# A change to a kernel

A Trainium2 kernel in raw Bass. Each change is traced through the code before it is run; then its result is given, and at the end why.

## The inputs

From the reference program:

~~~python
D_MODEL = 1024
BATCH = 1
SEQ = 512
DEPTH = 1
GRID_W = 64
CTX_LEN = 256
N_MIXERS = 2
RMS_EPS = 1e-6
HG_HEADS = 8
HG_KDIM = D_MODEL // HG_HEADS
HG_VDIM = D_MODEL // HG_HEADS
HG_CHUNK = 64
N_HG = (DEPTH + N_MIXERS - 1) // N_MIXERS
S5_GROUP = 16
S5_GROUPS = D_MODEL // S5_GROUP
S5_STATE = 64
S5_EIG_MAX = -1e-4
S5_DT_MIN = 1e-3
S5_DT_MAX = 1e-1
N_S5 = DEPTH // N_MIXERS
N_EXPERTS = 32
TOP_K = 4
D_FF = D_MODEL
SWIGLU_ALPHA = 1.702
SWIGLU_LIMIT = 7.0
MOE_BLOCK = 128
kernel_name = "hybrid_hgrn2_s5_moe_prefix_dit"
F32 = jnp.float32
_drawn_inputs = setup_inputs
def setup_inputs(seed: int = 0) -> dict:
    key = jax.random.key(seed)
    keys = iter(jax.random.split(key, 40))
    def normal(shape, scale):
        return jax.random.normal(next(keys), shape, F32) * scale
    def gain(shape):
        return 1.0 + normal(shape, 0.02)
    d, g, p, gc = D_MODEL, S5_GROUPS, S5_STATE, S5_GROUP
    n_idx = jnp.arange(p, dtype=F32)
    return {
        "x": normal((BATCH, SEQ, d), 1.0),
        "c": normal((BATCH, d), 1.0),
        "ctx": normal((BATCH, CTX_LEN, d), 1.0),
        "c_ctx": normal((d,), 1.0),
        "mod_w": normal((DEPTH, d, 6 * d), d ** -0.5),
        "mod_b": normal((DEPTH, 6 * d), 0.02),
        "norm1_g": gain((DEPTH, d)),
        "norm2_g": gain((DEPTH, d)),
        "hg_w_in": normal((N_HG, d, 5 * d), d ** -0.5),
        "hg_lb_logits": normal((N_HG + 1, 2, d), 0.1),
        "hg_norm_g": gain((N_HG, d)),
        "hg_w_out": normal((N_HG, d, d), d ** -0.5),
        "s5_a_re": -0.5 + normal((N_S5, 2, g, p), 0.01),
        "s5_a_im": math.pi * n_idx + normal((N_S5, 2, g, p), 0.01),
        "s5_log_dt": jax.random.uniform(next(keys), (N_S5, 2, g), F32, math.log(S5_DT_MIN), math.log(S5_DT_MAX)),
        "s5_b_re": normal((N_S5, g, p, gc), (2 * gc) ** -0.5),
        "s5_b_im": normal((N_S5, g, p, gc), (2 * gc) ** -0.5),
        "s5_c_re": normal((N_S5, 2, g, gc, p), p ** -0.5),
        "s5_c_im": normal((N_S5, 2, g, gc, p), p ** -0.5),
        "s5_d": normal((N_S5, d), 1.0),
        "s5_w_glu": normal((N_S5, d, 2 * d), d ** -0.5),
        "s5_b_glu": normal((N_S5, 2 * d), 0.02),
        "router_w": normal((DEPTH, d, N_EXPERTS), d ** -0.5),
        "router_b": normal((DEPTH, N_EXPERTS), 0.01),
        "moe_w1": normal((DEPTH, N_EXPERTS, d, 2 * D_FF), d ** -0.5),
        "moe_b1": normal((DEPTH, N_EXPERTS, 2 * D_FF), 0.02),
        "moe_w2": normal((DEPTH, N_EXPERTS, D_FF, d), D_FF ** -0.5),
        "moe_b2": normal((DEPTH, N_EXPERTS, d), 0.02),
        "final_g": gain((d,)),
    }
def setup_inputs(seed=0):
    import zlib
    import numpy as np
    out = dict(_drawn_inputs(seed))
    spreads = {}
    factors = {'ctx': 3.467,
     'hg_lb_logits': 5.943,
     'router_b': 2.955,
     'moe_b1': 6.654,
     'moe_b2': 8.0,
     'final_g': 2.726}
    for name, (base, spread) in spreads.items():
        noise = np.random.default_rng([zlib.crc32(name.encode()), seed]).standard_normal(out[name].shape)
        drawn = base * np.exp(spread * noise) if base else spread * noise
        out[name] = jnp.asarray(drawn.astype(out[name].dtype))
    for name, factor in factors.items():
        out[name] = (out[name] * factor).astype(out[name].dtype)
    return out
~~~

## The kernel

This version passes the check below. Parts that the changes do not touch are left out, as marked.

~~~python
import numpy as np
import concourse.bass as bass
from concourse import mybir
from contextlib import ExitStack
F32 = mybir.dt.float32
BF16 = mybir.dt.bfloat16
I32 = mybir.dt.int32
U32 = mybir.dt.uint32
F32R = mybir.dt.float32r
ALU = mybir.AluOpType
ACT = mybir.ActivationFunctionType
AX_X = mybir.AxisListType.X
P = 128
D = 1024
DK = D // P
LAT, CTX = 512, 256
TOK = LAT + CTX
LT, CT, TT = LAT // P, CTX // P, TOK // P
CH = 64
NCH = LAT // CH
E, TOPK = 32, 4
# ... lines 22 to 32 left out
SIG_MAX = float(1.0 / (1.0 + np.exp(-ALPHA * LIMIT)))
# ... lines 34 to 38 left out
H = DK
class Steps:
    def __init__(self, engine, sem):
        self.engine, self.sem, self.count, self.base = engine, sem, 0, 0
    def mark(self, ins):
        ins.then_inc(self.sem, 1)
        self.count += 1
        return self.count
    def wait(self, count=None):
        self.engine.wait_ge(self.sem, self.base + (self.count if count is None else count))
    def link(self, ins):
        self.mark(ins)
        self.wait()
def build(nc, x, c, ctx_in, c_ctx, mod_c, mod_w, mod_b, norm1_g, norm2_g, hg_w_in, hg_lb_logits, hg_norm_g,
# ... lines 53 to 59 left out
    with ExitStack() as stack:
# ... lines 61 to 70 left out
        ring_t = sb("ring_t", [P, 4096])
# ... lines 72 to 82 left out
        sgk = [take(TOK) for _ in range(2)]
        bc = [take(TOK) for _ in range(2)]
        ko = [take(TOK) for _ in range(2)]
        qe = [take(LAT) for _ in range(2)]
        ke = [take(LAT) for _ in range(2)]
        qs, sgq, sgg = (take(LAT) for _ in range(3))
        assert at[0] <= 8192
        at[0] = 8192
        lfq = [take(TOK) for _ in range(2)]
        gs = take(LAT)
        pm = [take(LAT).rearrange("p (a t) -> p a t", a=LT) for _ in range(2)]
        st = [take(NCH * P).rearrange("p (c v) -> p c v", c=NCH) for _ in range(2)]
        koT = [take(TOK).rearrange("p (i k) -> p i k", i=TT) for _ in range(2)]
# ... lines 96 to 119 left out
        ident = sb("ident", [P, P])
        ones = sb("ones", [P, P])
# ... lines 122 to 136 left out
        sh2_col, G2_col, eye4 = cols[:, 0:DK], cols[:, DK:2 * DK], cols[:, 32:32 + E]
        late = arena[:, 23552:24576]
        sh2_wide = late.rearrange("p (k t) -> p k t", k=DK)
        lgT = late[:, 0:LAT]
        def hT(i, half):
            if i == LT - 1:
                return rows2[:, half * 512:half * 512 + 512].rearrange("p (k t) -> p k t", k=4)
            return ogT[:, 4 * half:4 * half + 4, i * P:(i + 1) * P]
        at2 = [0]
        def rtake(n):
            at2[0] += n
            return ring_t[:, at2[0] - n:at2[0]]
        lg = rtake(LT * E).rearrange("p (i e) -> p i e", i=LT)
        v8 = rtake(LT * 8).rearrange("p (i e) -> p i e", i=LT)
        i8 = rtake(LT * 8).rearrange("p (i e) -> p i e", i=LT).bitcast(U32)
        i8f = rtake(LT * 8).rearrange("p (i e) -> p i e", i=LT)
        oh, ohd = (late[:, n * 512:n * 512 + 512].rearrange("p (i k e) -> p i k e", i=LT, k=TOPK) for n in range(2))
        msk = rtake(LT * E).rearrange("p (i e) -> p i e", i=LT)
        io_e = rtake(E)
        wexp, wd = (rtake(LT * E).rearrange("p (i e) -> p i e", i=LT) for _ in range(2))
        nmax = rtake(LT)
        pt0, pt1 = (rtake(LT * P // 2).bitcast(BF16).rearrange("p (i s) -> p i s", i=LT) for _ in range(2))
        es = rtake(LT)
        cntc, nbc = (rtake(1) for _ in range(2))
        thr, over = rtake(LAT // G), rtake(LAT // G)
        io_c, past = rtake(NBT), rtake(NBT)
# ... lines 163 to 169 stand in the diff
        by_rank = rtake(2)[0:E]
        def half(n):
            return rtake(n // 2)[0:E].bitcast(BF16)
        nb16, idb16 = half(P), half(P)
        stb16 = nb16
        nr16, gt16, rt16 = half(E), half(E), half(E)
        ind16 = half(NBT)
        assert at2[0] <= 2 * D
        kw16 = sb("kw16", [P, LT, 4, E + 1], BF16)
        kf = sb("kf", [P, LT * TOPK])
        idx_f = sb("idx_f", [P, 9])
        q_col = sb("q_col", [P, 1])
        tok_n = [sb(f"tok_n{i}", [P, 1], U32) for i in range(2)]
        row_n = [sb(f"row_n{i}", [P, 1], U32) for i in range(2)]
        row_s = [sb(f"row_s{i}", [P, 1], U32) for i in range(2)]
        w_n = [sb(f"w_n{i}", [P, 1]) for i in range(2)]
        w_s = [sb(f"w_s{i}", [P, 1]) for i in range(2)]
        bef = sb("bef", [P, NBT])
        ed_t = bef[0:E, 0:E]
        tab_e = sb("tab_e", [1, NBT], I32)
        tab_words = nc.alloc_sbuf_tensor_at("tab_words", [1, 2 * NBT + 2], I32, offset=place["res"] + 4 * NW)
        tab_ld = tab_words[:, 2:2 * NBT + 2].rearrange("p (b w) -> p b w", w=2)
        tab_nf = past[0:1]
        tab_nn = sb("tab_nn", [1, 2])
        tab_n = sb("tab_n", [1, 2], I32)
        slot_io = sb("slot_io", [P, P])
# ... lines 196 to 212 left out
        def at_place(name, base, offset, n):
            return nc.alloc_sbuf_tensor_at(name, [P, n], F32R, offset=place[base] + 4 * offset)
        aT_hi, aT_lo = at_place("aT_hi", "aT_t", 0, DK * LAT), at_place("aT_lo", "x_sb", 0, DK * LAT)
        a_tmp = ogT
        aTc_hi = at_place("aTc_hi", "aT_t", DK * LAT, DK * CTX)
        aTc_lo = [at_place(f"aTc_lo{k}", "bias3", k * CTX, CTX) for k in range(6)] \
            + [at_place("aTc_lo6", "pt", 0, CTX), at_place("aTc_lo7", "kw16", 0, CTX)]
        wv_hi, wv_lo = at_place("wv_hi", "arena", 0, DK * D), at_place("wv_lo", "arena", DK * D, DK * D)
        wh_hi = [at_place(f"wh_hi{s}", "arena", 16384 + s * 2 * D, D) for s in range(4)]
        wh_lo = [at_place(f"wh_lo{s}", "arena", 16384 + s * 2 * D + D, D) for s in range(4)]
        def mv(n):
            return rows2[:, n * NW:(n + 1) * NW]
        XT, sig, act_a, aT2 = [mv(0), mv(3)], mv(1), mv(2), mv(4)
        xg = [mv(5), mv(6)]
        y_sb = [mv(7), nc.alloc_sbuf_tensor_at("y_sb1", [P, NW], F32, offset=place["res"])[:, :]]
        ygat = arena[:, 0:16384].rearrange("p (i k n) -> p i k n", i=LT, k=TOPK)
        hx = arena[:, 16384:20480].rearrange("p (i n) -> p i n", i=LT)
        g2_row, fin_row = arena[:, 20480:21504], arena[:, 21504:22528]
        sq_out, b2_x = arena[:, 22528:23552], arena[:, 23552:24576]
        wd4 = ogT[:, 0, :].rearrange("p (i q e) -> p i q e", i=LT, q=QT)
        wdT = ogT[:, 1, :]
        ps = [stack.enter_context(nc.psum_tensor(f"ps{i}", [P, 512], F32)) for i in range(8)]
        def w1_slot(par, pos):
            return w1a[:, pos, :] if par == 0 else big_b[:, B1_AT[pos], :]
        def w2_slot(par, m, a):
            return w2a[:, 2 * m + a, :] if par == 0 else big_b[:, B2_AT[m], a * D:(a + 1) * D]
        names = """lbx_ok lbe_ok dve_gla dve_ew fin_s ld_vec ld_x ld_ctx ld_rw ld_mb consts pool_s dve_s act_s
        vecs_ps cols_ok c_sig csil_ok mod_ps mod_ok stdev_ok xn_ok xT_ps xc_ps aT_lat_ok aT_ctx_ok
        v_ps v_ev_a v_ev_d ah_ok al_ok wvh_ok wvl_ok whh_ok whl_ok gm_ok
        zc_ps zf_ps zb_ps q_ps g_ps a_ps b_ps o_ps oT_ps
# ... lines 243 to 249 stand in the diff
        ld_a1 = [sem(f"ld_a1_{k}") for k in range(DK)]
        ld_a2 = [sem(f"ld_a2_{k}") for k in range(4)]
        ld_wh = [sem(f"ld_wh{s}") for s in range(4)]
        sec_done = [S["zf_ps"], S["zb_ps"], S["q_ps"], S["g_ps"]]
        ld_mod = [sem(f"ld_mod{s}") for s in range(2)]
        ld_wout = [sem(f"ld_wout{n}") for n in range(2)]
        ROWS_IN = 32 + 16 * (LT + QT + 2)
        gath = [*ld_wh, *ld_mod, *ld_wout]
        GATHERED = [16 * H + 16] * 4 + [16 * DK + 16] * 2 + [32] * 2
        ld_w1 = [ld_a1, [sem(f"ld_b1_{k}") for k in range(DK)]]
        ld_w2 = [ld_a2, [sem(f"ld_b2_{k}") for k in range(4)]]
        ld_xg = [sem(f"ld_xg{i}") for i in range(2)]
        y_st = [sem(f"y_st{i}") for i in range(2)]
        v_tile = (*range(CT, TT), *range(CT))
        frow = [S["frow_st"], S["frow_st1"]]
        V_BANK = (0, 1, 2, 3, 4, 5, 0, 1, 2, 3, 4, 5)
        V_AFTER = (0, 0, 0, 0, 0, 0, 0, 1, 2, 3, 4, 5)
        YO_BANK = (1, 3, 0, 2, 4, 7, 5, 6)
        YO_ORDER = (0, 4, 1, 5, 2, 3, 6, 7)
        HT_ORDER = ((0, 0), (0, 1), (1, 0), (1, 1), (2, 0), (2, 1), (3, 0), (3, 1))
        HT_BANK = ((1, 4), (1, 4), (0, 4), (2, 1))
        def added(j):
            return YO_ORDER.index(j) + 1
        def turned(i, half):
            return HT_ORDER.index((i, half)) + 1
# ... lines 275 to 281 left out
        def _(sp):
# ... lines 283 to 345 left out
            for row, to in ((1, sh2_col), (2, G2_col)):
                sp.dma_start(to, mrows[row].rearrange("(k p) -> p k", p=P),
# ... lines 348 to 351 left out
            for row, to in enumerate((g1_row, sh2_row, G2_row)):
                sp.dma_start(to, mrows[row].partition_broadcast(P)).then_inc(S["ld_mrow"], 16)
# ... lines 354 to 358 left out
            for part in range(3):
                sp.dma_start(b_raw[part * E:(part + 1) * E, :], moe_b1).then_inc(S["ld_br"], 16)
# ... lines 361 to 363 left out
            def load_w2(par, e, k):
                to = w2a[:, 2 * k:2 * k + 2, :] if par == 0 else \
                    big_b[:, B2_AT[k], :].rearrange("p (a n) -> p a n", a=2)
                sp.dma_start(to, moe_w2[bass.ds(e * FF + 2 * k * P, 2 * P), :].rearrange("(a p) n -> p a n", p=P)
# ... lines 368 to 400 left out
            sp.wait_ge(S["tab_ok"], 1)
            n_pairs = sp.value_load(tab_n[0:1, 0:1], min_val=1, max_val=NPAIR_MAX)
            with sp.Fori(0, n_pairs) as i:
                _, words = nc.values_load_multi_w_load_instructions(
                    tab_words[0:1, bass.ds(i * 4 + 4, 6)], engines=[mybir.EngineType.SP], min_val=0, max_val=E - 1,
                    skip_runtime_bounds_check_because="experts are clamped to E - 1 and marks are 0 or 1 where written")
                for par in range(2):
                    e_next, new_next = words[2 * par:2 * par + 2]
                    e_over, new_over = words[2 * par + 2:2 * par + 4]
                    def over_w1(first, last):
                        with sp.If(new_over):
                            for pos in range(first, last):
                                sp.wait_ge(S["w1_used"], i * (2 * W1C) + (par * W1C + pos + 1))
                                load_w1(par, e_over, pos)
                        with sp.Else():
                            for pos in range(first, last):
                                sp.wait_ge(S["w1_used"], i * (2 * W1C) + (par * W1C + pos + 1))
                                sp.sem_inc(ld_w1[par][pos], 16)
# ... lines 419 to 423 left out
                    with sp.Else():
                        for k in range(W2C):
                            sp.wait_ge(S["w2_used"], i * (2 * W2C) + (par * W2C + k + 1))
                            sp.sem_inc(ld_w2[1 - par][k], 16)
# ... lines 428 to 446 left out
        def _(pool):
            me = Steps(pool, S["pool_s"])
            me.mark(pool.memset(ones[:, :], 1.0))
            me.mark(pool.memset(ident[:, :], 0.0))
# ... lines 451 to 454 left out
            pool.affine_select(out=ident[:, :], in_=ident[:, :], compare_op=ALU.not_equal, fill=1.0, base=0,
                               pattern=[[-1, P]], channel_multiplier=1).then_inc(S["consts"], 1)
            pool.affine_select(out=tri[:, :], in_=ones[:, :], compare_op=ALU.is_gt, fill=0.0, base=0,
# ... lines 458 to 464 left out
            for half in range(2):
                r = slice(half * CH, (half + 1) * CH)
                me.link(pool.affine_select(out=mkf[r, 0], in_=mkf[r, 0], compare_op=ALU.is_ge, fill=0.0, base=0,
                                           pattern=[[0, LT], [1, CH]], channel_multiplier=-1))
                me.link(pool.affine_select(out=mkf[r, 1], in_=mkf[r, 1], compare_op=ALU.is_ge, fill=0.0, base=0,
# ... lines 470 to 472 left out
            for n, rank in enumerate(ORDER):
                me.mark(pool.memset(seq[:, n:n + 1], float(rank)))
            me.mark(pool.memset(none[:, :], 0.0))
            me.wait()
            pool.tensor_copy(ident16[:, :], ident[0:E, 0:E]).then_inc(S["consts"], 1)
# ... lines 478 to 480 left out
            for part in range(1, 3):
                r = slice(part * E, (part + 1) * E)
                for _ in range(part):
                    me.link(pool.tensor_tensor(b_raw[r], b_raw[r], bias3[r, :], ALU.subtract))
                    me.link(pool.tensor_copy(bias3[r, :], b_raw[r]))
            pool.sem_inc(S["bias_ok"], 1)
            pool.wait_ge(S["yo_ps"], 6)
            pool.iota(io_e, pattern=[[1, E]], base=0, channel_multiplier=0,
                      allow_small_or_imprecise_dtypes=True).then_inc(S["consts"], 1)
            pool.iota(io_c.rearrange("p (b s) -> p b s", s=2), pattern=[[1, NBT // 2], [4 * E, 2]], base=0,
                      channel_multiplier=0, allow_small_or_imprecise_dtypes=True).then_inc(S["consts"], 1)
            pool.iota(slot_io[:, :].rearrange("p (q t) -> p q t", q=QT), pattern=[[0, QT], [1, G]], base=1,
                      channel_multiplier=0, allow_small_or_imprecise_dtypes=True).then_inc(S["consts"], 1)
            pool.iota(thr, pattern=[[G, LAT // G]], base=0, channel_multiplier=0,
                      allow_small_or_imprecise_dtypes=True).then_inc(S["consts"], 1)
            pool.iota(kf[:, :].rearrange("p (i k) -> p i k", i=LT), pattern=[[0, LT], [TOPK * LAT, TOPK]],
                      base=TOPK * LAT, channel_multiplier=0,
                      allow_small_or_imprecise_dtypes=True).then_inc(S["consts"], 1)
            for part in range(3):
                pool.wait_ge(S["consts"], 10 + part)
                pool.iota(pmod[part * E:(part + 1) * E, :], pattern=[[0, 1]], base=0, channel_multiplier=1,
                          allow_small_or_imprecise_dtypes=True).then_inc(S["consts"], 1)
            pool.wait_ge(S["consts"], 13)
            pool.iota(kb_row, pattern=[[-1, E]], base=0, channel_multiplier=0,
                      allow_small_or_imprecise_dtypes=True).then_inc(S["consts"], 1)
            pool.wait_ge(S["consts"], 14)
            me.mark(pool.iota(kb_col, pattern=[[0, 1]], base=0, channel_multiplier=-1,
                              allow_small_or_imprecise_dtypes=True))
            me.mark(pool.iota(io_one, pattern=[[1, E]], base=-E, channel_multiplier=0,
# ... lines 510 to 516 stand in the diff
            me.link(pool.memset(kb_col[0:1], 2 * FAR))
            me.mark(pool.memset(kw16[:, :, :, E:E + 1], 0.0))
            me.mark(pool.memset(dm_all[:, :, E:E + 1], -1.0))
            for q in range(QT):
                me.link(pool.memset(q_col[q * G:(q + 1) * G, :], float(q)))
            me.mark(pool.memset(ids[:, :, :], 0.0))
            me.wait()
            pool.iota(ids[:, :, 0:1], pattern=[[0, LT], [0, 1]], base=0, channel_multiplier=QT,
                      allow_small_or_imprecise_dtypes=True).then_inc(S["consts"], 1)
            pool.iota(ids[:, :, 1:2], pattern=[[QT * P, LT], [0, 1]], base=0, channel_multiplier=0,
                      allow_small_or_imprecise_dtypes=True).then_inc(S["consts"], 1)
            pool.wait_ge(S["consts"], N_CONST)
            pool.wait_ge(S["mrow_st"], 16)
            for i in range(2):
                me.mark(pool.memset(xg[i], 0.0))
                me.mark(pool.memset(y_sb[i], 0.0))
                me.mark(pool.memset(row_s[i][:, :], int(FAR)))
            me.wait()
            def gather(par):
                pool.indirect_dma_start(out=xg[par], out_offset=None, in_=fquarters,
                                        in_offset=bass.IndirectOffsetOnAxis(ap=tok_n[par][:, :], axis=0),
                                        bounds_check=LAT * QT - 1, oob_is_err=False).then_inc(ld_xg[par], 16)
            def scatter(par):
                pool.indirect_dma_start(out=yquarters,
                                        out_offset=bass.IndirectOffsetOnAxis(ap=row_s[par][:, :], axis=0),
                                        in_=y_sb[par], in_offset=None, bounds_check=TOPK * LAT * QT - 1,
# ... lines 543 to 551 left out
            pool.wait_ge(S["tab_ok"], 1)
            n_pairs = pool.value_load(tab_n[0:1, 0:1], min_val=1, max_val=NPAIR_MAX)
            with pool.Fori(0, n_pairs) as i:
                for par in range(2):
                    pool.wait_ge(S["idx_ok"], i * 2 + (par + 3))
                    pool.wait_ge(S["xt_ok"], i * 2 + (par + 1))
                    pool.sem_inc(S["go"], 1)
# ... lines 559 to 561 left out
                    pool.sem_inc(S["go"], 1)
                    scatter(par)
        @block.scalar
        def _(act):
# ... lines 566 to 571 left out
            def deviations(tiles):
                for i in tiles:
                    src = xv[:, i, :] if i < CT else x_sb[:, i - CT, :]
                    if me.count:
# ... lines 576 to 579 left out
                A(rst[:, r], stat[:, r], ACT.Sqrt, bias=eps_t[:, :], scale=1.0 / D).then_inc(S["stdev_ok"], 1)
# ... lines 581 to 588 left out
            def a_context(j):
                act.wait_ge(S["xc_ps"], j + 1)
                A(aT_ctx[:, j, :], ps[6][:, 0:CTX], ACT.Identity, bias=modc[:, j, 1:2],
# ... lines 592 to 623 left out
            base = me.count
            per_head = 8
            def head(h, prev, split):
                me.base, me.count = base + per_head * h, 0
# ... lines 628 to 656 left out
                for d in range(2):
                    A(ko[d], sgk[d], ACT.Ln, bias=hc[:, d:d + 1], scale=hc[:, 2 + d:3 + d]).then_inc(S["lnf_ok"], 1)
# ... lines 659 to 662 left out
                for d in range(2):
# ... lines 664 to 675 left out
                    act.sem_inc(S["exp_ok"], 1)
                assert me.count == per_head
# ... lines 678 to 687 left out
            def rms(h1):
                act.wait_ge(S["ss_ok"], h1)
                A(rs4[:, :], ss4[:, :], ACT.Ln, bias=eps_t[:, :], scale=1.0 / P).then_inc(S["rs_ok"], 1)
# ... lines 691 to 699 left out
            me.base, me.count = base + per_head * H, 0
            act.wait_ge(S["og_ok"], H)
            def deviation(i):
# ... lines 703 to 705 left out
                    act.wait_ge(frow[i % 2], 16)
                if me.count:
                    me.wait()
                me.mark(A(f_two[:, i % 2, :], x_sb[:, i, :], ACT.Square, accum_out=stat[:, 8 + i:9 + i]))
                me.wait()
                A(rst[:, 8 + i:9 + i], stat[:, 8 + i:9 + i], ACT.Sqrt, bias=eps_t[:, :],
                  scale=1.0 / D).then_inc(S["stdev2_ok"], 1)
            def hT_copy(i):
                act.wait_ge(S["hT_ps"], turned(i, 0))
                A(hT(i, 0), ps[HT_BANK[i][0]][:, :].rearrange("p (k t) -> p k t", k=4), ACT.Copy).then_inc(S["hT_a"], 1)
            def lgT_copy(i):
                act.wait_ge(S["lT_ps"], i + 1)
                A(lgT[:, i * P:(i + 1) * P], ps[7][:, i * P:(i + 1) * P], ACT.Copy).then_inc(S["lT_ok"], 1)
            deviation(0)
            deviation(1)
            hT_copy(0)
            lgT_copy(0)
            hT_copy(1)
            lgT_copy(1)
            hT_copy(2)
            deviation(2)
            lgT_copy(2)
            hT_copy(3)
            deviation(3)
            lgT_copy(3)
            act.wait_ge(S["e_v_ok"], 1)
# ... lines 732 to 751 stand in the diff
                act.wait_ge(S["fin_sq"], 2 * i + 2)
                if i:
                    me.wait()
                me.mark(A(sq_out, ygat[:, i, 0, :], ACT.Square, accum_out=stat[:, 12 + i:13 + i]))
                me.wait()
                A(rst[:, 12 + i:13 + i], stat[:, 12 + i:13 + i], ACT.Sqrt, bias=eps_t[:, :],
                  scale=1.0 / D).then_inc(S["fin_std"], 1)
        @block.vector
        def _(dve):
            V = nc.vector
            me = Steps(dve, S["dve_s"])
            dve.wait_ge(S["vecs_ps"], 1)
            V.tensor_copy(cols[:, :], ps[0][:, 0:112]).then_inc(S["cols_ok"], 1)
            dve.wait_ge(S["c_sig"], 1)
            dve.wait_ge(S["cols_ok"], 1)
            me.link(V.tensor_tensor(csil[:, :, :].rearrange("p k j -> p j k"),
                                    cols[:, 0:16].rearrange("p (j k) -> p j k", j=2),
                                    sc16[:, :].rearrange("p (j k) -> p j k", j=2), ALU.mult))
            V.tensor_copy(c32[:, :, 0:2], csil[:, :, :]).then_inc(S["csil_ok"], 1)
            V.tensor_copy(c32[:, :, 2:QD], csil[:, :, 0:1].broadcast_to([P, DK, QD - 2])).then_inc(S["csil_ok"], 1)
            lb0 = cols[:, 72:88].rearrange("p (d h) -> p d h", d=2)
            lb1 = cols[:, 88:104].rearrange("p (d h) -> p d h", d=2)
            hd = hcols[:, :, :].rearrange("p h j -> p j h")
            me.link(V.tensor_tensor(hd[:, 0:2], lb0, lb1, ALU.max))
            me.mark(V.tensor_tensor(hd[:, 2:4], lb0, hd[:, 0:2], ALU.subtract))
            me.mark(V.tensor_tensor(hd[:, 4:6], lb1, hd[:, 0:2], ALU.subtract))
            me.wait()
            dve.sem_inc(S["lbx_ok"], 1)
# ... lines 780 to 786 left out
            def mod_columns(n):
# ... lines 788 to 791 left out
                for s in range(2):
                    at = 8 * s + 4 * n
                    me.mark(V.tensor_tensor(modc[:, at:at + 4, :].rearrange("p (b j) m -> p b j m", b=2),
                                            ps[7][:, 256:512].rearrange("p (j q m) -> p q j m", j=2, q=QT)
                                            [:, 2 * s:2 * s + 2, :, 0:2],
                                            cols[:, 16 + at:20 + at].rearrange("p (b j) -> p b j", b=2).unsqueeze(3)
                                            .broadcast_to([P, 2, 2, 2]), ALU.add))
                me.wait()
                V.scalar_tensor_tensor(G1[:, 4 * n:4 * n + 4, :], modc[:, 8 + 4 * n:12 + 4 * n, :], 1.0,
                                       cols[:, 64 + 4 * n:68 + 4 * n].unsqueeze(2).broadcast_to([P, 4, 2]),
                                       ALU.add, ALU.mult).then_inc(S["mod_ok"], 1)
                dve.wait_ge(S["mod_ok"], 2 * n + 2)
            def less_a(j):
                cs = slice(j * LAT, (j + 1) * LAT)
                dve.wait_ge(S["ah_ok"], j + 1)
                V.tensor_tensor(aT_lo[:, cs], a_tmp[:, j, :], aT_hi[:, cs].bitcast(F32),
                                ALU.subtract).then_inc(S["al_ok"], 1)
            mod_columns(0)
            for j in range(DK):
# ... lines 811 to 816 left out
                V.tensor_tensor(wv_lo[:, j * D:(j + 1) * D], w_sq[:, j, :],
                                wv_hi[:, j * D:(j + 1) * D].bitcast(F32), ALU.subtract).then_inc(S["wvl_ok"], 1)
# ... lines 819 to 825 left out
            for k in range(DK):
                V.tensor_tensor(aTc_lo[k][:, :], aT_ctx[:, k, :], aTc_hi[:, k * CTX:(k + 1) * CTX].bitcast(F32),
                                ALU.subtract).then_inc(S["al_ok"], 1)
            def split_lo(h, s):
                dve.wait_ge(S["whh_ok"], 4 * h + (s + 1))
                V.tensor_tensor(wh_lo[s][:, :].rearrange("p (k n) -> p k n", k=DK), wh[:, s],
                                wh_hi[s][:, :].bitcast(F32).rearrange("p (k n) -> p k n", k=DK),
                                ALU.subtract).then_inc(S["whl_ok"], 1)
# ... lines 834 to 843 left out
            me.mark(V.tensor_scalar(hd[:, 4:6], hd[:, 0:2], 1.0, None, ALU.subtract))
# ... lines 845 to 848 left out
            me.link(V.tensor_tensor(ed_t, seq[:, :], ident[0:E, 0:E], ALU.mult))
            me.link(V.tensor_reduce(rank_c[:, :], ed_t, AX_X, ALU.add))
# ... lines 851 to 873 left out
            def states(h1):
                gla.base, gla.count = 16 * (h1 - 1), 0
                dve.wait_ge(S["b_ps"], h1)
                for d in range(2):
                    first = 0 if d == 0 else NCH - 1
                    gla.mark(V.tensor_copy(st[d][:, first, :], ps[4][:, d * P:(d + 1) * P]))
# ... lines 880 to 889 left out
                dve.sem_inc(S["st_ok"], 1)
            def squares(h1):
                dve.wait_ge(S["sq_ok"], h1)
                V.tensor_reduce(ss4[:, :], sq.rearrange("p (n v) -> p n v", n=LT), AX_X, ALU.add).then_inc(S["ss_ok"], 1)
            def normed_rows(h1):
                dve.wait_ge(S["rs_ok"], 2 * h1)
                V.tensor_tensor(osb.rearrange("p (n v) -> p n v", n=LT),
                                ps[5][:, :].rearrange("p (n v) -> p n v", n=LT),
                                rs4[:, :].unsqueeze(2).broadcast_to([P, LT, P]), ALU.mult).then_inc(S["on_ok"], 1)
# ... lines 899 to 902 left out
            def decays(h, d):
# ... lines 904 to 912 left out
                V.tensor_tensor(qe[d].rearrange("p (c t) -> p c t", c=NCH), bl,
                                bl[:, :, iref:iref + 1].broadcast_to([P, NCH, CH]),
                                ALU.subtract).then_inc(S["bm_ok"], 1)
                ew.mark(V.tensor_tensor(ko[d][:, CTX:TOK].rearrange("p (c t) -> p c t", c=NCH),
                                        bl[:, :, ilast:ilast + 1].broadcast_to([P, NCH, CH]), bl,
                                        ALU.subtract))
# ... lines 919 to 921 left out
            def head(h, prev, split):
                ew.base, ew.count = 6 * h, 0
# ... lines 924 to 965 left out
                dve.sem_inc(S["ew_ok"], 1)
                if prev is None:
                    mod_rows_add()
                assert ew.count == 6
# ... lines 970 to 975 left out
            V.tensor_copy(sh2_wide, sh2_col.unsqueeze(2).broadcast_to([P, DK, P])).then_inc(S["shb_ok"], 1)
            for q in range(QT):
                V.tensor_copy(eye4[q * G:(q + 1) * G, :], ident[q * G:(q + 1) * G, q * G:(q + 1) * G]
# ... lines 979 to 983 left out
            V.tensor_tensor(rw[:, :, :], rw[:, :, :], G2_col.unsqueeze(2).broadcast_to([P, DK, E]),
# ... lines 985 to 990 left out
            V.tensor_copy(ones16[:, :], ones[:, :])
# ... lines 992 to 1028 left out
            me.link(V.tensor_tensor(lg, ps[3][:, 0:LT * E].rearrange("p (i e) -> p i e", i=LT),
                                    rst[:, 8:8 + LT].unsqueeze(2).broadcast_to([P, LT, E]), ALU.mult))
            me.link(V.tensor_tensor(lg, lg, rb_row[:, :].unsqueeze(1).broadcast_to([P, LT, E]), ALU.add))
# ... lines 1032 to 1038 left out
            V.tensor_scalar(nmax, v8[:, :, 0], -1.0, None, ALU.mult).then_inc(S["e_v_ok"], 1)
            me.wait()
            for k in range(TOPK):
                me.mark(V.tensor_tensor(oh[:, :, k, :], io_e.unsqueeze(1).broadcast_to([P, LT, E]),
                                        i8f[:, :, k:k + 1].broadcast_to([P, LT, E]), ALU.is_equal))
            me.wait()
            me.mark(V.tensor_tensor(msk, oh[:, :, 0, :], oh[:, :, 1, :], ALU.add))
            me.mark(V.tensor_tensor(ohd[:, :, 0, :], oh[:, :, 2, :], oh[:, :, 3, :], ALU.add))
            me.wait()
            me.link(V.tensor_tensor(msk, msk, ohd[:, :, 0, :], ALU.add))
            V.tensor_copy(msk16[:, :, :], msk).then_inc(S["msk_ok"], 1)
            def transpose_x(par, count):
                dve.wait_ge(ld_xg[par], count)
# ... lines 1052 to 1056 left out
            def index(par, weighted):
# ... lines 1058 to 1064 left out
                me.mark(V.scalar_tensor_tensor(col(2), got(2), float(-TOPK * LAT), col(0), ALU.add, ALU.add))
# ... lines 1066 to 1068 left out
            def choose(par, b):
                V.tensor_scalar(sel[par][:, :], (bef[0:96, bass.ds(b, 1)] if not isinstance(b, int)
                                                 else bef[0:96, b:b + 1]).broadcast_to([96, G]),
                                pmod[0:96, :], None, ALU.is_equal).then_inc(S["sel_ok"], 1)
            kf4 = kf[:, :].rearrange("p (i k) -> p i k", i=LT)
            me.link(V.tensor_tensor(ohd[:, :, :, 0:2], oh[:, :, :, 0:2],
                                    kf4.unsqueeze(3).broadcast_to([P, LT, TOPK, 2]), ALU.mult))
            with nc.allow_low_precision(reason="one nonzero multiple of 2048, exact in bf16"):
                me.link(V.tensor_reduce(kw16[:, :, 0, 0:2], ohd[:, :, :, 0:2].rearrange("p i k e -> p i e k"), AX_X, ALU.add))
            ranks = ps[3][:, 0:LT * E].rearrange("p (i e) -> p i e", i=LT)
            dve.wait_ge(S["tab_ps"], 2)
            me.link(V.scalar_tensor_tensor(dm_all[:, :, 0:2], ranks[:, :, 0:2], 1.0, msk[:, :, 0:2], ALU.add, ALU.mult))
            def hot_tile(i, e, to=pt):
                V.tensor_scalar(to[:, i, :], slot_io[:, :], dm_all[:, i, e], None, ALU.is_equal)
            def choice(e, n=4):
                V.tensor_copy(ids[:, :, 2:2 + n], kw16[:, :, 0:n, e].squeeze(3)).then_inc(S["pt_ok"], 1)
            def next_slots():
                me.mark(V.tensor_scalar(slot_io[:, :], slot_io[:, :], float(G), None, ALU.add))
# ... lines 1087 to 1095 left out
                hot_tile(i, slice(0, 1), pt0)
            choice(slice(0, 1), 1)
            dve.wait_ge(S["tab_ps"], 1)
            me.link(V.tensor_copy(cntc[0:E], ps[6][0:E, 0:1]))
            me.link(V.tensor_tensor(over[0:E], thr[0:E], cntc[0:E].broadcast_to([E, LAT // G]), ALU.is_lt))
            me.link(V.tensor_reduce(nbc[0:E], over[0:E], AX_X, ALU.add))
            me.link(V.scalar_tensor_tensor(nbc[0:E], kb_col, 0.0, nbc[0:E], ALU.is_gt, ALU.max))
            V.tensor_copy(nb16, nbc[0:E].broadcast_to([E, P])).then_inc(S["row_ok"], 1)
            me.mark(V.scalar_tensor_tensor(key_c, nbc[0:E], float(E), kb_col, ALU.mult, ALU.add))
            dve.wait_ge(S["xi_ps"], 1)
            index(0, False)
            dve.wait_ge(S["tab_ps"], 3)
            me.mark(V.tensor_copy(n_row, ps[6][0:E, 8:8 + E]))
            me.link(V.scalar_tensor_tensor(key, ps[6][0:E, 8:8 + E], float(E), kb_row, ALU.mult, ALU.add))
            V.tensor_scalar(gt16, key, key_c, None, ALU.is_lt).then_inc(S["row_ok"], 1)
            hot_tile(0, slice(1, 2), pt1)
            dve.wait_ge(S["tab_ps"], 4)
            me.wait()
            me.mark(V.scalar_tensor_tensor(pick[:, 0, :], ps[6][0:E, 64:64 + E], rank_c[:, :], n_row,
                                           ALU.is_equal, ALU.mult))
            me.mark(V.scalar_tensor_tensor(pick[:, 1, :], ps[6][0:E, 64:64 + E], rank_c[:, :], io_one,
                                           ALU.is_equal, ALU.mult))
            me.mark(V.tensor_scalar(rt16, ps[6][0:E, 64:64 + E], rank_c[:, :], None, ALU.is_equal))
            me.wait()
            me.link(V.tensor_reduce(by_rank, pick, AX_X, ALU.add))
            V.tensor_copy(nr16, by_rank[:, 0:1].broadcast_to([E, E])).then_inc(S["row_ok"], 1)
# ... lines 1122 to 1165 stand in the diff
            me.link(V.tensor_scalar(bef[:, :], ps[7][:, 0:NBT], float(E), None, ALU.add))
            me.mark(V.tensor_tensor(tab_nf[:, 2:NBT], bef[0:1, 2:NBT], bef[0:1, 0:NBT - 2], ALU.not_equal))
            me.mark(V.tensor_scalar(tab_ld[:, :, 0], bef[0:1, :], float(E - 1), None, ALU.min))
            me.wait()
            me.mark(V.scalar_tensor_tensor(tab_nf[:, 2:NBT], bef[0:1, 2:NBT], float(E) - 0.5, tab_nf[:, 2:NBT],
                                           ALU.is_lt, ALU.mult))
            me.mark(V.tensor_copy(tab_e[:, :], bef[0:1, :]))
            me.wait()
            me.link(V.tensor_copy(tab_ld[:, :, 1], tab_nf))
            dve.sem_inc(S["tab_ok"], 1)
            me.link(V.scalar_tensor_tensor(dm, ranks, 1.0, msk, ALU.add, ALU.mult))
            dve.sem_inc(S["y_ok"], 2)
            one_hot(2, 0)
            choose(0, 0)
            dve.wait_ge(S["tab_ps"], 7)
            for par in range(2):
                me.link(V.tensor_copy(idx_f[:, 6:9], ps[7][:, 8 * par:8 * par + 3]))
                slot_weights(par)
                me.wait()
            n_pairs = dve.value_load(tab_n[0:1, 0:1], min_val=1, max_val=NPAIR_MAX)
            base2 = me.base + me.count
            n_in = 2 * 9 + 1
            me.wait()
            dve.sem_inc(S["ring_free"], 1)
            with dve.Fori(0, n_pairs) as i:
                me.base, me.count = base2 + n_in * i, 0
# ... lines 1192 to 1212 left out
                assert me.count == n_in
# ... lines 1214 to 1219 left out
            w_part = lambda n: kw16[:, :, n, 0:E].unsqueeze(2).broadcast_to([P, LT, QT, E])
# ... lines 1221 to 1224 left out
            for i in range(LT):
                dve.wait_ge(gath[2 * i + 1], GATHERED[2 * i + 1])
                total = ygat[:, i, 0, :]
                me.link(V.tensor_tensor(total, total, ygat[:, i, 1, :], ALU.add))
                for n in range(2):
                    c0 = slice(n * 512, n * 512 + 512)
                    dve.wait_ge(S["sum_ps"], 2 * i + n + 2)
                    V.tensor_tensor(total[:, c0], total[:, c0], ps[2 * i + n][:, :], ALU.add).then_inc(S["fin_sq"], 1)
# ... lines 1233 to 1236 left out
        def _(pe):
# ... lines 1238 to 1240 left out
            tr(ps[0][:, 0:112], vecs, ident[0:112, 0:112]).then_inc(S["vecs_ps"], 1)
            def transpose_xn(j):
                if j >= 2:
                    pe.wait_ge(S["aT_lat_ok"], j - 1)
                for n in range(LT):
                    last = tr(ps[4 + j % 2][:, n * P:(n + 1) * P], xv[:, CT + n, j * P:(j + 1) * P], ident[:, :])
                last.then_inc(S["xT_ps"], 1)
            def transpose_context(j):
                if j:
                    pe.wait_ge(S["aT_ctx_ok"], j)
                for n in range(CT):
                    last = tr(ps[6][:, n * P:(n + 1) * P], xv[:, n, j * P:(j + 1) * P], ident[:, :])
# ... lines 1253 to 1262 left out
            def mod_turned(n):
                pe.wait_ge(S["mod_ok"], 2 * n + 1)
                for j in range(2):
                    last = tr(ps[7][:, 256 + j * P:256 + (j + 1) * P], modt[n][:, j * P:(j + 1) * P], ident[:, :])
# ... lines 1267 to 1344 left out
            def scores(h1):
# ... lines 1346 to 1352 left out
                for d in range(2):
                    for n in range(LT):
                        tr(ps[5 if d == 0 else 7][:, n * P:(n + 1) * P], ko[d][:, CTX + n * P:CTX + (n + 1) * P],
                           ident[:, :])
                    for n in range(CT):
                        last = tr(ps[6][:, (d * CT + n) * P:(d * CT + n + 1) * P], ko[d][:, n * P:(n + 1) * P],
                                  ident[:, :])
# ... lines 1360 to 1389 left out
            def turned_back(h1):
                pe.wait_ge(S["on_ok"], h1)
                for n in range(LT):
                    last = tr(ps[6][:, n * P:(n + 1) * P], osb[:, n * P:(n + 1) * P], ident[:, :])
# ... lines 1394 to 1430 left out
            def out_part(j, first, last_k):
                i, n = j % LT, j // LT
                for k in range(first, last_k):
# ... lines 1434 to 1437 left out
            def h_turned(i, half):
                pe.wait_ge(S["h_ok"], added(i + LT * half))
                for k in range(4):
                    at = (4 * half + k) * P
                    last = tr(ps[HT_BANK[i][half]][:, k * P:(k + 1) * P], x_sb[:, i, at:at + P], ident[:, :])
# ... lines 1443 to 1513 left out
            pe.wait_ge(S["msk_ok"], 1)
            for i in range(LT):
                last = mm(ps[6][0:E, 0:2], msk16[:, i, :], ones16[:, 0:2], start=(i == 0), stop=(i == LT - 1))
            last.then_inc(S["tab_ps"], 1)
# ... lines 1518 to 1521 left out
            last.then_inc(S["tab_ps"], 1)
            def slots_of(count, hot=pt, n=6):
                pe.wait_ge(S["pt_ok"], count)
# ... lines 1525 to 1528 left out
            pe.wait_ge(S["row_ok"], 1)
            mm(ps[6][0:E, 8:8 + E], nb16[:, 0:E], ident16[:, :], start=True, stop=True).then_inc(S["tab_ps"], 1)
            pe.wait_ge(S["row_ok"], 2)
            mm(ps[6][0:E, 64:64 + E], ones16[0:E, 0:E], gt16, start=True, stop=True).then_inc(S["tab_ps"], 1)
            pe.wait_ge(S["row_ok"], 3)
            mm(ps[6][0:E, 96:96 + E], nr16, ident16[:, :], start=True, stop=True).then_inc(S["tab_ps"], 1)
            slots_of(2, pt1, 4)
            def z_chunk(bank, par, pos, count):
                pe.wait_ge(ld_w1[par][pos], count + 16 * (1 - par))
# ... lines 1538 to 1542 left out
            pe.sem_inc(S["w2_used"], W2C)
            pe.wait_ge(S["xt_ok"], 1)
            for pos in range(AHEAD):
                z_chunk(ps[2], 0, pos, 16)
                if pos == TABLE_BEHIND:
                    pe.wait_ge(S["row_ok"], 5)
                    for i in range(LT):
                        mm(ps[3][:, i * E:(i + 1) * E], stb16, rt16, start=False, stop=True, skip_group_check=True)
                    mm(ps[7][:, 0:NBT], idb16, ind16, start=True, stop=True).then_inc(S["tab_ps"], 1)
            pe.wait_ge(S["tab_ok"], 1)
            n_pairs = pe.value_load(tab_n[0:1, 0:1], min_val=1, max_val=NPAIR_MAX)
            for par, hot in enumerate((pt0, pt1)):
                for i in range(LT):
                    last = mm(ps[7][:, 8 * par:8 * par + 3], hot[:, i, :], kw16[:, i, 1:4, par], start=(i == 0),
                              stop=(i == LT - 1))
            last.then_inc(S["tab_ps"], 1)
# ... lines 1559 to 1588 left out
            for i in range(LT):
                last = tr(ps[7][:, i * P:(i + 1) * P], wd4[:, i, :, :].rearrange("p q e -> p (q e)"), ident[:, :])
            last.then_inc(S["sum_ps"], 1)
            pe.wait_ge(S["ld_rw"], ROWS_IN)
            for b in range(2 * LT - 1):
                mm(ps[b][:, :], ident[:, :], hx[:, b // 2, (b % 2) * 512:(b % 2) * 512 + 512], start=True, stop=False)
            pe.wait_ge(S["wdT_ok"], 1)
            b = 2 * LT - 1
            mm(ps[b][:, :], ident[:, :], hx[:, b // 2, (b % 2) * 512:(b % 2) * 512 + 512], start=True, stop=False)
# ... lines 1598 to 1602 left out
            for i in range(LT):
                pe.wait_ge(gath[2 * i], GATHERED[2 * i])
                for n in range(2):
                    for k in (2, 3):
                        last = mm(ps[2 * i + n][:, :], ident[:, :], ygat[:, i, k, n * 512:n * 512 + 512], start=False,
# ... lines 1608 to 1635 left out
~~~

## The check

Each version is built for the chip and then run in the instruction-level simulator with its race detector on. The run must end, and the outputs must be finite and agree with the reference within bounds. A version can fail by a data race, a semaphore race, a deadlock, NaN or inf, wrong values, a read of memory that it has not written, or a refusal by the build. The simulator fills memory that was never written with NaN and refuses most reads of bytes that still belong to an earlier tile.

## Change 1, to the kernel above

~~~diff
--- before.py
+++ after.py
@@ -163,7 +163,7 @@
         kb_row, n_row, key = (rtake(E)[0:E] for _ in range(3))
         kb_col, key_c, end_c = (rtake(1)[0:E] for _ in range(3))
         io_one = rtake(E)[0:E]
-        so_far, lead, n_neg, behind = (rtake(E + 1)[0:E] for _ in range(4))
+        so_far, ahead, minus, behind = (rtake(E + 1)[0:E] for _ in range(4))
         more = key
         at_2 = rtake(2)[0:E]
         pick = dealt = rtake(2 * E)[0:E].rearrange("p (a e) -> p a e", a=2)
@@ -243,7 +243,7 @@
         zc_sig zf_sig zb_sig q_sig g_sig qs_ok gs_ok koT_ok pm_ok st_ok on_ok sq_ok ss_ok rs_ok og_ok
         hc_ok lnf_ok b_ok bm_ok bo_ok exp_ok ew_ok
         mod_used modq_ok bias_ok yo_ps h_ok stdev2_ok f_ok hT_ps hT_a hT_d lT_ps lT_ok lg_ps shb_ok cb_ps rw_ok
-        e_v_ok e_w_ok msk_ok tab_ps row_ok dealt_ok tab_ok
+        e_v_ok e_w_ok msk_ok tab_ps row_ok tab_ok
         frow_st frow_st1 pt_ok xi_ps idx_ok rows_ok go xt_ok z_ps sig_ok at_ok y_ok
         w1_used w2_used sel_ok ld_br ring_free h_st mrow_st ld_mrow wdT_ok b2_ok sum_ps fin_sq fin_std fin_ok out_st""".split()
         S = {n: sem(n) for n in names}
@@ -510,7 +510,7 @@
                               allow_small_or_imprecise_dtypes=True))
             for n in range(2):
                 me.mark(pool.memset(kb_row[:, n:n + 1], float((2 - n) * FAR)))
-            for t in (so_far, lead, behind):
+            for t in (so_far, ahead, minus, behind):
                 me.mark(pool.memset(t[:, 0:1], 0.0))
             me.wait()
             me.link(pool.memset(kb_col[0:2], FAR))
@@ -732,20 +732,13 @@
             for i in range(LT):
                 A(wexp[:, i, :], lg[:, i, :], ACT.Exp, bias=nmax[:, i:i + 1]).then_inc(S["e_w_ok"], 1)
             A(junk[:, :], eps_t[:, :], ACT.Sigmoid)
-            act.wait_ge(S["row_ok"], 4)
-            for j in range(E):
-                if j:
-                    me.wait()
-                me.mark(A(lead[:, j + 1:j + 2], lead[:, j:j + 1], ACT.Abs, bias=n_neg[:, j:j + 1]))
-            me.wait()
-            act.sem_inc(S["dealt_ok"], 1)
             act.wait_ge(S["tab_ok"], 1)
             n_pairs = act.value_load(tab_n[0:1, 0:1], min_val=1, max_val=NPAIR_MAX)
             with act.Fori(0, n_pairs) as i:
                 for par in range(2):
                     act.wait_ge(S["z_ps"], i * 2 + (par + 1))
                     A(sig, ps[2 + par][:, 0:NW], ACT.Sigmoid, scale=ALPHA).then_inc(S["sig_ok"], 1)
-            me.base, me.count = base + per_head * H + LT + E, 0
+            me.base, me.count = base + per_head * H + LT, 0
             act.wait_ge(S["sum_ps"], 1)
             A(wdT, ps[7][:, :], ACT.Copy).then_inc(S["wdT_ok"], 1)
             for i in range(LT):
@@ -1122,44 +1115,63 @@
             me.mark(V.tensor_copy(idb16, by_rank[:, 1:2].broadcast_to([E, P])))
             hot_tile(1, slice(1, 2), pt1)
             dve.wait_ge(S["tab_ps"], 5)
-            V.tensor_scalar(n_neg[:, 0:E], ps[6][0:E, 96:96 + E], -1.0, None, ALU.mult).then_inc(S["row_ok"], 1)
-            me.mark(V.tensor_tensor_scan(so_far[:, 1:E + 1], ones[0:E, 0:E], ps[6][0:E, 96:96 + E], 0.0, ALU.mult,
-                                         ALU.add))
+            me.link(V.tensor_tensor_scan(so_far[:, 1:E + 1], ones[0:E, 0:E], ps[6][0:E, 96:96 + E], 0.0, ALU.mult, ALU.add))
+            V.sem_inc(S["row_ok"], 1)
+            def deal(first, last):
+                for j in range(first, last):
+                    total = so_far[:, j + 1:j + 2]
+                    if j > first:
+                        me.wait()
+                    me.mark(V.tensor_scalar(ahead[:, j + 1:j + 2], minus[:, j:j + 1], total, ahead[:, j:j + 1],
+                                            ALU.add, ALU.max))
+                    me.mark(V.tensor_scalar(minus[:, j + 1:j + 2], ahead[:, j:j + 1], total, minus[:, j:j + 1],
+                                            ALU.subtract, ALU.min))
             hot_tile(2, slice(1, 2), pt1)
             hot_tile(3, slice(1, 2), pt1)
             choice(slice(1, 2), 1)
             dve.wait_ge(S["e_w_ok"], LT)
             me.mark(V.tensor_tensor(wd, wexp, msk, ALU.mult))
+            deal(0, 2)
             dve.wait_ge(S["xi_ps"], 2)
             index(1, False)
             next_slots()
-            me.link(V.tensor_reduce(es, wd, AX_X, ALU.add))
+            me.mark(V.tensor_reduce(es, wd, AX_X, ALU.add))
+            deal(2, 4)
+            me.wait()
             me.mark(V.reciprocal(es, es))
             me.mark(V.tensor_scalar(ohd[:, :, 0, :], oh[:, :, 0, :], kf[:, 0:1], None, ALU.mult))
-            me.wait()
-            me.mark(V.tensor_tensor(wd, wd, es.unsqueeze(2).broadcast_to([P, LT, E]), ALU.mult))
+            deal(4, 6)
             for k in range(1, TOPK):
                 to = kw16[:, :, 0, 0:E] if k == TOPK - 1 else ohd[:, :, k, :]
-                me.link(V.scalar_tensor_tensor(to, oh[:, :, k, :], kf[:, k:k + 1], ohd[:, :, k - 1, :], ALU.mult, ALU.add))
+                me.wait()
+                me.mark(V.scalar_tensor_tensor(to, oh[:, :, k, :], kf[:, k:k + 1], ohd[:, :, k - 1, :], ALU.mult, ALU.add))
+                deal(3 * k + 3, 3 * k + 6)
+            me.wait()
+            me.mark(V.tensor_tensor(wd, wd, es.unsqueeze(2).broadcast_to([P, LT, E]), ALU.mult))
+            deal(15, 20)
             transpose_x(0, 16)
             for part in range(1, 4):
-                me.link(V.tensor_copy(kw16[:, :, part, 0:E], wd))
+                me.wait()
+                me.mark(V.tensor_copy(kw16[:, :, part, 0:E], wd))
+                deal(4 * part + 16, 4 * part + 18)
                 if part < 3:
-                    me.link(V.tensor_tensor(wd, wd, kw16[:, :, part, 0:E], ALU.subtract))
-            dve.wait_ge(S["dealt_ok"], 1)
-            me.mark(V.scalar_tensor_tensor(more, lead[:, 0:E], -1.0, n_neg[:, 0:E], ALU.mult, ALU.is_gt))
-            me.mark(V.tensor_tensor(dealt[:, 0, :], so_far[:, 0:E], lead[:, 0:E], ALU.subtract))
+                    me.wait()
+                    me.mark(V.tensor_tensor(wd, wd, kw16[:, :, part, 0:E], ALU.subtract))
+                    deal(4 * part + 18, 4 * part + 20)
+            deal(30, E)
+            me.wait()
+            me.mark(V.tensor_tensor(more, ahead[:, 0:E], ahead[:, 1:E + 1], ALU.not_equal))
+            me.mark(V.tensor_tensor(dealt[:, 0, :], so_far[:, 0:E], ahead[:, 0:E], ALU.subtract))
             me.wait()
             me.link(V.tensor_tensor_scan(behind[:, 1:E + 1], more, none[:, :], 0.0, ALU.not_equal, ALU.add))
-            me.link(V.scalar_tensor_tensor(dealt[:, 1, :], behind[:, 0:E], float(8 * E), dealt[:, 0, :], ALU.mult, ALU.add))
-            me.link(V.scalar_tensor_tensor(dealt, dealt, 0.5, ident[0:E, 0:E].unsqueeze(1).broadcast_to([E, 2, E]),
-                                           ALU.mult, ALU.mult))
+            me.link(V.scalar_tensor_tensor(dealt[:, 1, :], behind[:, 0:E], float(4 * E), dealt[:, 0, :], ALU.mult, ALU.add))
+            me.link(V.tensor_tensor(dealt, dealt, ident[0:E, 0:E].unsqueeze(1).broadcast_to([E, 2, E]), ALU.mult))
             me.link(V.tensor_reduce(at_2, dealt, AX_X, ALU.add))
             me.mark(V.tensor_scalar(stb16, at_2[:, 0:1].broadcast_to([E, P]), float(G), None, ALU.mult))
             me.mark(V.scalar_tensor_tensor(end_c, by_rank[:, 0:1], 1.0, at_2[:, 1:2], ALU.mult, ALU.add))
             me.link(V.tensor_scalar(past[0:E], io_c[0:E], at_2[:, 1:2], None, ALU.is_ge))
             V.scalar_tensor_tensor(ind16, io_c[0:E], end_c, past[0:E], ALU.is_lt, ALU.mult).then_inc(S["row_ok"], 1)
-            me.mark(V.tensor_scalar(tab_n[:, 0:1], so_far[0:1, E:E + 1], lead[0:1, E:E + 1], 0.5, ALU.add, ALU.mult))
+            me.mark(V.tensor_copy(tab_n[:, 0:1], ahead[0:1, E:E + 1]))
             dve.wait_ge(S["row_ok"], 5)
             me.mark(V.memset(tab_nf[:, 0:2], 0.0))
             dve.wait_ge(S["tab_ps"], 6)
~~~

### Trace

1. The diff, in order.
- Ring names: `so_far, lead, n_neg, behind` become `so_far, ahead, minus, behind`, still four of E+1 columns.
- `dealt_ok` leaves the semaphore list.
- Pool: memsets of column 0 go from three tiles to four, `minus` added.
- Scalar: the 32-trip `Abs` loop, `wait_ge(row_ok, 4)` and the `dealt_ok` increment go; the later `me.base` loses `E`.
- Vector: the `n_neg` write goes; the scan is linked; `V.sem_inc(row_ok, 1)` follows; `deal(first, last)` is defined.
- Vector: calls of `deal` are spread among the weight work, and several `link`s become `wait` plus `mark`.
- Vector: new formulas for `more`, `dealt`, `tab_n`.

2. Space. Four tiles of 33 columns remain four of 33, so `assert at2[0] <= 2 * D` sees the same total.

3. Is the arithmetic the same? Let M be the longer queue, m the shorter, S their sum, n the next count. Old: `lead` = M-m and lead' = |lead-n|. New: `ahead` = M and `minus` = -M, with `total` = S+n. Then `minus + total` = m+n, and the maximum with `ahead` is M'. `ahead - total` = -(m+n), and the minimum with `minus` is -M'. With n = 3, 2, 2 from zero: ahead is 3, 3, 4 and minus is -3, -3, -4; the old leads are 3, 1, 1, and (S+lead)/2 is 3, 3, 4. They agree.

4. Derived values. Old `more` was lead < n; M' differs from M exactly when m+n > M, the same test. `so_far - ahead` is m, where the old value was 2m halved later. `4 * E` without the 0.5 equals `8 * E` with it. `tab_n` as `ahead[0:1, E:E + 1]` equals (S+lead)/2. These are small whole numbers, exact in fp32.

5. Operand rules. `tensor_scalar` takes `minus[:, j:j+1]` with two pointer scalars, `total` and `ahead[:, j:j+1]`, all fp32 in SBUF. The Trainium skill's page on DVE scalar operands requires two pointer scalars to share a dtype, which they do. All start at partition 0.

6. First reads at j = 0. `ahead[:, 0]` and `minus[:, 0]` come from Pool memsets, before Pool's `me.wait()` and before `ids` is cleared and the last `consts` increments are made. Vector's own consts wait is in omitted lines. Vector's `choice(slice(0, 1), 1)` already writes over the cleared `ids` before the deal, so that path has to be ordered after those memsets. `so_far[:, 1]` is linked before `deal(0, 2)`.

7. Scalar counts. Marks before the final stage are `per_head * H` after `base` plus four in `deviation`, so `LT` = 4 is right once 32 marks are gone. The next Scalar wait is `tab_ok`, later than all the removed waits guarded. Nothing printed still uses `dealt_ok`.

8. `row_ok`. Increments 1 to 3 sit on `nb16`, `gt16`, `nr16`. PE issues the matmul that gives `tab_ps` 5 only after `row_ok` 3. The fourth is the `sem_inc` after the linked scan, the fifth is on `ind16`. PE and Vector wait for 5; no printed line waits for 4. Before `ind16`, the link on `past` waits for all marks, covering `rt16`, `idb16`, `stb16`, `end_c`. No ambiguity there.

9. Inside `deal`: the line `if j > first: me.wait()` leaves the first trip with no wait of its own. The `ahead` and `minus` instructions of one trip write column j+1 and read column j, so they need no order between themselves. Trip j+1 does read what trip j wrote. Question: does a wait stand before every call?

10. Early calls.
- `deal(0, 2)`: j = 1 waits.
- `deal(2, 4)` reads column 2. Between stand `index(1, False)` and `next_slots()`, partly omitted. The old code needed a wait in that stretch too, since `wd` was marked just before it and reduced just after. A total wait there covers `deal(0, 2)` as well.
- `deal(4, 6)`: the `me.wait()` before `reciprocal` stands between.
- k = 1, 2, 3 give `deal(6, 9)`, `deal(9, 12)`, `deal(12, 15)`, each behind a `me.wait()`.
- `deal(15, 20)` is behind the wait before the `wd` multiply.

11. The `part` loop.
- part 1: wait, copy, `deal(20, 22)`; wait, subtract, `deal(22, 24)`.
- part 2: wait, copy, `deal(24, 26)`; wait, subtract, `deal(26, 28)`.
- part 3: wait, copy, `deal(28, 30)`. Here `if part < 3` is false, so its `me.wait()` is not issued.

12. Next comes `deal(30, E)`. The j = 29 trip issues two marked instructions writing `ahead[:, 30:31]` and `minus[:, 30:31]`. The following instruction is j = 30 with `first` = 30, so no wait is issued. It reads `minus[:, 30:31]` as stream and `ahead[:, 30:31]` as pointer scalar. The second j = 30 instruction reads both again. The last wait before them was at j = 29, before those writes were issued.

13. Does engine order close it? The Trainium skill's page on VectorE perf modes says the DRAIN does not make a same-engine read after write safe: a `[P,1]` value used as the next instruction's pointer scalar was read stale. One intervening instruction removed that effect in the measurement, but `minus[:, 30]` is written by the immediately preceding instruction and read by the next. No semaphore is between. The printed code otherwise puts a link or wait between dependent Vector instructions.

14. The rest. j = 31 waits, and `me.wait()` stands before `more` and the first `dealt`. `es`, `ohd` and `wd` each have a wait between write and use: reciprocal to multiply spans the k loop's waits, and `kw16` part 3 is waited for at j = 29. `tab_n` reads `ahead[:, 32]`, long waited for.

15. Weighing. The recurrence, counts, space and removed handshake hold. The one fault is the missing wait between `deal(28, 30)` and `deal(30, E)`, present on every schedule because it is in straight-line code. Nothing earlier in the printed lines fails. The forecast is that the race detector reports a read of column 30 of `minus` or `ahead` not ordered after its write, before any output is compared.

Verdict before the run: it fails with a data race (chance of passing: 5 in 100).

### Result

The version failed with a data race.

~~~text
RaceCondition: Single-core race (core 0)
READ(ring_t) without proper synchronization with prior op WRITE(ring_t) which is DVE instruction #660, but this READ is only synchronized with DVE instructions through #658.
Prior Instruction I-2100 : DVE TensorScalarPtr out=[dt.float32@ring_t_set+1653:[[4096, 32], [1, 1]]] in=[dt.float32@ring_t_set+1619:[[4096, 32], [1, 1]], dt.float32@ring_t_set+1587:[[4096, 32], [1, 1]], dt.float32@ring_t_set+1652:[[4096, 32], [1, 1]]] op0=AluOpType.subtract reverse0=False op1=AluOpType.min reverse1=False apply_transpose=False is_tensor_scalar_addr=False is_scalar_tensor_tensor=False is_tensor_tensor_scan=False negate_second_output=False  update:S[dve_s]++1
Current Instruction I-2101 : DVE TensorScalarPtr out=[dt.float32@ring_t_set+1621:[[4096, 32], [1, 1]]] in=[dt.float32@ring_t_set+1653:[[4096, 32], [1, 1]], dt.float32@ring_t_set+1588:[[4096, 32], [1, 1]], dt.float32@ring_t_set+1620:[[4096, 32], [1, 1]]] op0=AluOpType.add reverse0=False op1=AluOpType.max reverse1=False apply_transpose=False is_tensor_scalar_addr=False is_scalar_tensor_tensor=False is_tensor_tensor_scan=False negate_second_output=False  update:S[dve_s]++1
~~~

## Trying a fix

Step 12 of the trace already found this. DVE #660 is trip 29 writing `minus[:, 30:31]`, ring column 1653; I-2101 is trip 30 reading it, synchronized only through #658. #659, the write of `ahead[:, 30:31]`, is uncovered too. One wait before `deal(30, E)` covers both.

~~~diff
--- before.py
+++ after.py
@@ -1159,4 +1159,5 @@
                     me.mark(V.tensor_tensor(wd, wd, kw16[:, :, part, 0:E], ALU.subtract))
                     deal(4 * part + 18, 4 * part + 20)
+            me.wait()
             deal(30, E)
             me.wait()
~~~

The added wait asks for every Vector mark so far, #660 included, so both trip 30 instructions read settled columns; trip 31 has its own wait. It adds no increment, so `base2` and all counts stay, and no ring space is taken. All the awaited marks precede it on the same engine, so it cannot deadlock. The remaining risk is a later fault in the new `more`, `dealt` or `tab_n` lines that the race hid; their recounted arithmetic agrees. Chance of passing: 93 in 100.

The patched version passed the check.

The run confirms that the missing wait was the only fault the check found; the patched version was not run on a chip. The patch cures the fault: trip 30 now starts behind the marks of trip 29. It adds no more order than needed and gives up no part of the change. Issuing the second `me.wait()` of the `part` loop outside `if part < 3` would do as well.

## Why change 1 failed

A same-engine read after write on VectorE needs a wait or an explicit drain between the two; the automatic DRAIN after each instruction does not make it safe. The rule comes from the message and from the Trainium skill's VectorE perf modes page, which measured stale reads on trn2, so a chip would likely be harmed through the recurrence. Before the change the whole chain was one Scalar loop with `if j: me.wait()`, so no boundary between calls existed, and Vector read its result behind `dealt_ok`.

The trace in hindsight. The forecast was right. Steps 11 and 12 decided it, and they hold. Step 10, on `deal(2, 4)`, inferred a wait in partly omitted lines, and step 6 inferred the order of the Pool memsets from `choice`. The patched version leaves the Pool memsets, `row_ok` and the removed `dealt_ok` handshake as they were, so the result settles those doubts for the simulator. It adds no wait before `deal(2, 4)` either, so the pass also bears out that column 2 is ordered there, in lines partly left out.

To carry over. When a serial chain on VectorE is cut into several calls whose first trip has no wait, check at every boundary between calls that a wait covering the last trip's writes is really issued on that path, above all on the last pass of a loop where a conditional branch holds the wait.
